# A change to a kernel

A Trainium2 kernel in raw Bass. Each change is traced through the code before it is run; then its result is given, and at the end why.

## The inputs

From the reference program:

~~~python
D_MODEL = 1024
BATCH = 1
SEQ = 256
DEPTH = 2
HEAD_DIM = 64
Q_BLOCK = 128
ROPE_THETA = 10000.0
NORM_EPS = 1e-6
A_HEADS = 8
A_KV_HEADS = 2
IDX_HEADS = 4
IDX_DIM = 64
DSA_TOPK = 256
B_HEADS = 8
B_KV_HEADS = 2
SWA_WINDOW = 128
C_HEADS = 8
C_KV_HEADS = 2
CMP_STRIDE = 16
CMP_LEN = 2 * CMP_STRIDE
CMP_HIDDEN = 128
SLC_BLOCK = 64
SLC_TOPN = 16
NSA_WINDOW = 512
D_HEADS = 8
Q_LORA = 256
KV_LORA = 128
NOPE_DIM = 64
ROPE_DIM = 32
V_DIM = 64
N_EVEN = (DEPTH + 1) // 2
N_ODD = DEPTH // 2
AB_SPLITS = (A_HEADS * HEAD_DIM, A_KV_HEADS * HEAD_DIM, A_KV_HEADS * HEAD_DIM, IDX_HEADS * IDX_DIM, IDX_DIM, IDX_HEADS, A_HEADS * HEAD_DIM, B_HEADS * HEAD_DIM, B_KV_HEADS * HEAD_DIM, B_KV_HEADS * HEAD_DIM, B_HEADS * HEAD_DIM)
AB_COLS = sum(AB_SPLITS)
AB_WIDTH = (A_HEADS + B_HEADS) * HEAD_DIM
CD_SPLITS = (C_HEADS * HEAD_DIM,) + (C_KV_HEADS * HEAD_DIM,) * 6 + (C_HEADS * 3, C_HEADS * HEAD_DIM, Q_LORA, KV_LORA, ROPE_DIM, D_HEADS * V_DIM)
DEPTH_2 = 1
N_MOD = 6
def setup_inputs(seed=0):
    out = dict(first_inputs(seed))
    for name, value in second_inputs(seed + 1).items():
        if name != "x":
            out[name + "_2"] = value
    return out
def setup_inputs(seed=0):
    import zlib
    import numpy as np
    out = dict(_drawn_inputs(seed))
    spreads = {}
    factors = {'a_qk_norm': 8.0,
     'a_kidx_norm': 3.982,
     'b_qk_norm': 8.0,
     'b_sinks': 64.0,
     'cd_norm': 4.69,
     'c_q_norm': 8.0,
     'c_k_norm': 8.0,
     'c_cmp_pe': 4.367,
     'd_q_lat_norm': 8.0,
     'd_kv_lat_norm': 7.853,
     'd_nope_norm': 8.0,
     'd_rope_norm': 8.0,
     'norm1_g_2': 40.739,
     'lambda_q1_2': 8.0,
     'lambda_k1_2': 8.0,
     'lambda_q2_2': 3.318,
     'lambda_k2_2': 8.0,
     'subln_g_2': 200.0,
     'pool_scale_2': 4.389,
     'norm2_g_2': 24.718,
     'b_router_group_2': 44.443,
     'b_router_expert_2': 48.363,
     'final_g_2': 25.505}
    for name, (base, spread) in spreads.items():
        noise = np.random.default_rng([zlib.crc32(name.encode()), seed]).standard_normal(out[name].shape)
        drawn = base * np.exp(spread * noise) if base else spread * noise
        out[name] = jnp.asarray(drawn.astype(out[name].dtype))
    for name, factor in factors.items():
        out[name] = (out[name] * factor).astype(out[name].dtype)
    return out
~~~

## The kernel

This version passes the check below. Parts that the changes do not touch are left out, as marked.

~~~python
import math
from contextlib import ExitStack
import numpy as np
import concourse.bass as bass
from concourse import mybir
P = 128
D = 1024
SEQ = 256
NT = SEQ // P
KD = D // P
HD = 64
NEG = -1.0e30
# ... lines 13 to 18 left out
CAP = 64
# ... lines 20 to 32 left out
def columns(order):
    at, out = 0, {}
    for name, _, n in order:
# ... lines 36 to 40 left out
CONST_SIZES = [("ident", P), ("cos64", NT * 64), ("sin64", NT * 64), ("cos32", NT * 32), ("sin32", NT * 32),
               ("ccos", 64), ("csin", 64), ("cosE", NT * 16), ("sinE", NT * 16), ("causal", P), ("band", P),
               ("cmpmask", NT * 16), ("rank", 8), ("fold", 64), ("before", P), ("iota", CAP)]
# ... lines 44 to 53 left out
CO, CO_N = offsets(CONST_SIZES)
# ... lines 55 to 61 left out
def build(nc, x, ab_w, ab_out_w, cd_w, cmp_w1, cmp_w2, uq_w, ukv_w, cd_out_w, ada_w, ada_b, in_w, pool_mt, pool_w,
# ... lines 63 to 66 left out
    with ctx:
# ... lines 68 to 93 left out
        hT = sb("hT", [P, KD, SEQ])
# ... lines 95 to 105 left out
        st = sb("st", [P, 64])
# ... lines 107 to 127 left out
        bank = [ctx.enter_context(nc.psum_tensor(f"bank{i}", [P, 512], F32)) for i in range(8)]
        MK = sb("MK", [P, NT, NE])
        PM = sb("PM", [P, NT, NE])
        crowd = sb("crowd", [P, 1], mybir.dt.int32)
# ... lines 132 to 138 left out
        ident = const("ident")
        scrA = PB[:, :, :].rearrange("p a n -> p (a n)")
        scrB = PTB[:, :, :, :].rearrange("p a b n -> p (a b n)")
        Dq = hT[:, :, :].rearrange("p k n -> p (k n)")[:, 0:1536].rearrange("p (t n) -> p t n", t=NT)
# ... lines 143 to 147 left out
        def ada_part(c):
            return QT[:, 13:15, :] if c < 7 else hT[:, 6:8, :]
# ... lines 150 to 208 left out
        hT_flat = hT[:, :, :].rearrange("p k n -> p (k n)")
# ... lines 210 to 244 left out
        def _(sp):
# ... lines 246 to 251 left out
            for i, (name, parts, _) in enumerate(chunks):
# ... lines 253 to 314 left out
            sp.wait_ge(*upto("flag", 1))
            crowded = sp.value_load(crowd[0:1, 0:1], min_val=0, max_val=1)
# ... lines 317 to 320 left out
            for t in range(NT):
                sp.wait_ge(*upto("out", t + 1))
                sp.dma_start(out[t * P:(t + 1) * P, :], X[:, t, :]).then_inc(sem("st"), 16)
            sp.wait_ge(*upto("st", 16 * NT))
# ... lines 325 to 330 left out
        def _(pool):
# ... lines 332 to 339 left out
        def _(act):
            def sumsq(src, dst, name, scratch):
                act.activation(scratch, src, ACT.Square, accum_out=dst).then_inc(sem(name), 1)
            def turned_rows(tag, t, col=None):
                act.wait_ge(*upto(tag + "_T", 2 * t + 1))
                ts = slice(t * P, (t + 1) * P)
                if col is None:
                    act.activation(hT[:, 0:4, ts], bank[4 + 2 * t][:, :].rearrange("p (k n) -> p k n", k=4), ACT.Copy)\
# ... lines 348 to 350 left out
                for k in range(4):
                    ins = act.activation(hT[:, k, ts], bank[4 + 2 * t][:, k * P:(k + 1) * P], ACT.Copy,
# ... lines 353 to 366 left out
            def squares_of_x(name, t):
                sumsq(X[:, t, :], st[:, t:t + 1], name + "_ss", Y[:, t, D:2 * D])
# ... lines 369 to 546 left out
            act.wait_ge(*upto("flag", 1))
            crowded = act.value_load(crowd[0:1, 0:1], min_val=0, max_val=1)
# ... lines 549 to 573 left out
        def _(v):
            count = {}
            def go(ins, name):
                ins.then_inc(sem(name), 1)
                count[name] = count.get(name, 0) + 1
# ... lines 579 to 582 left out
            def means(k, scale, rws=P, a=0):
                go(v.tensor_scalar(st2[0:rws, a:a + k], st[0:rws, a:a + k], scale, EPS, ALU.mult, ALU.add), "ms")
# ... lines 585 to 590 left out
            def turned_rows(tag, t, col=None):
                v.wait_ge(*upto(tag + "_T", 2 * t + 2))
                dst = hT[:, 4:8, t * P:(t + 1) * P]
# ... lines 594 to 648 left out
            def tab(name, t, n):
                a, _ = CO[name]
# ... lines 651 to 744 left out
            def latent_sums(t):
                v.wait_ge(*upto("d_sq", 2 * t + 2))
                sq = Dsq[:, t, 0:768].rearrange("p (h d) -> p h d", h=8)
                go(v.tensor_reduce(st[:, 0:8], sq[:, :, 0:64], AX.X, ALU.add), "dve")
                link(v.tensor_reduce(st[:, 8:16], sq[:, :, 64:96], AX.X, ALU.add))
                go(v.tensor_reduce(st[:, 16:24], heads(Dsq[:, t, 768:1280], 8), AX.X, ALU.add), "dve")
                link(v.tensor_scalar(st[:, 8:16], st[:, 8:16], 2.0, None, ALU.mult))
# ... lines 752 to 769 left out
            def heads_normed(t):
                v.wait_ge(*upto("esub_sq", t + 1))
                o = slice(4 * t, 4 * t + 4)
                link(v.tensor_reduce(st[:, o], heads(Y[:, t, 2048:2560], 4, 128), AX.X, ALU.add))
# ... lines 774 to 790 left out
            go(v.tensor_copy(identb[:, :], ident), "masks")
# ... lines 792 to 797 left out
            for t in range(NT):
                v.wait_ge(*upto("ab_sq", t + 1))
                link(v.tensor_reduce(st[:, 21 * t:21 * t + 21], heads(scratch[t][0][:, 0:1344], 21), AX.X, ALU.add))
# ... lines 801 to 819 left out
            def index_scores(t):
                return hT[:, t, 0:P * (t + 1)]
# ... lines 822 to 834 left out
            def topk_during(u):
                if u < 4:
# ... lines 837 to 843 left out
                    if u % 2:
                        K = P * (t + 1)
                        link(v.tensor_scalar(work, work, -2.0e38, NEG, ALU.is_gt, ALU.mult))
# ... lines 847 to 853 left out
            for t in range(NT):
                v.wait_ge(*upto("cd_sq", t + 1))
                sq, s0 = scratch[t][0], st[:, 15 * t:15 * t + 15]
# ... lines 857 to 909 left out
            link(v.tensor_reduce(st[0:N_CMP, 0:2], heads(kcv[0:N_CMP, 2, :], 2), AX.X, ALU.add))
# ... lines 911 to 933 left out
            for t in range(NT):
# ... lines 935 to 940 left out
                link(v.tensor_reduce(st[:, 0:8], pc[:, :, 0:N_CMP], AX.X, ALU.max))
                link(v.tensor_scalar(st[:, 0:8], st[:, 0:8], NEG * 1e-10, None, ALU.max))
                link(v.memset(pc[:, :, N_CMP:16], NEG))
                link(v.tensor_tensor(pc[:, :, 0:N_CMP], pc[:, :, 0:N_CMP], bc_dim(st[:, 0:8], 8, N_CMP), ALU.subtract), "c_shift")
                v.wait_ge(*upto("c_exp", t + 1))
                link(v.tensor_reduce(st[:, 8:16], pc[:, :, 0:N_CMP], AX.X, ALU.add))
                link(v.tensor_scalar(st[:, 8:16], st[:, 8:16], 1e-30, None, ALU.max))
                link(v.reciprocal(st[:, 16:24], st[:, 8:16]))
                link(v.tensor_tensor(st[:, 16:24], st[:, 16:24],
                                     gates[:, t, :].rearrange("p (h j) -> p h j", j=3)[:, :, 0], ALU.mult))
                v.wait_ge(*upto("c_pv", t + 1))
                link(v.tensor_tensor(heads(Y[:, t, 0:512], 8), heads(bank[6][:, :], 8), bc_dim(st[:, 16:24], 8), ALU.mult), "c_done")
# ... lines 953 to 998 left out
            def first_best(vals, n, hot, sc):
                link(v.tensor_reduce(st[:, 0:2], vals, AX.X, ALU.max))
                link(v.tensor_tensor(sc, vals, each(st[:, 0:2], n), ALU.is_equal))
                link(v.tensor_tensor(sc, sc, rank[:, 0:n].unsqueeze(1).to_broadcast([P, NT, n]), ALU.mult))
                link(v.tensor_reduce(st[:, 2:4], sc, AX.X, ALU.max))
                link(v.tensor_tensor(hot, sc, each(st[:, 2:4], n), ALU.is_equal))
# ... lines 1005 to 1007 left out
            lg, ghot = rt[:, :, 0, :], rt[:, :, 3, 0:4]
            first_best(lg[:, :, 0:4], 4, ghot, rt[:, :, 4, 4:8])
            link(v.tensor_tensor(rt[:, :, 1, 0:4], lg[:, :, 0:4], each(st[:, 0:2], 4), ALU.subtract), "r_g")
            el, masked = rt[:, :, 2, 0:8], rt[:, :, 0, 4:36].rearrange("p t (g e) -> p t g e", g=4)
            link(v.tensor_tensor(masked, masked, ghot.unsqueeze(3).to_broadcast([P, NT, 4, 8]), ALU.mult))
            link(v.tensor_reduce(el, masked.rearrange("p t g e -> p t e g"), AX.X, ALU.add))
            hot1, hot2 = rt[:, :, 3, 8:16], rt[:, :, 3, 16:24]
            first_best(el, 8, hot1, rt[:, :, 4, 8:16])
            link(v.scalar_tensor_tensor(out=rt[:, :, 4, 16:24], in0=hot1, scalar=REMOVED, in1=el, op0=ALU.mult, op1=ALU.add))
            link(v.tensor_tensor(el, el, each(st[:, 0:2], 8), ALU.subtract), "r_e")
            first_best(rt[:, :, 4, 16:24], 8, hot2, rt[:, :, 4, 24:32])
            def by_group(out, vals):
                return v.tensor_tensor(out[:, :, :].rearrange("p t (g e) -> p t g e", g=4),
                                       vals.unsqueeze(2).to_broadcast([P, NT, 4, 8]),
                                       ghot.unsqueeze(3).to_broadcast([P, NT, 4, 8]), ALU.mult)
            link(v.tensor_tensor(hot1, hot1, hot2, ALU.add))
            go(by_group(MK, hot1), "mk")
            v.wait_ge(*upto("r_ge", 2))
            v.wait_ge(*upto("r_ee", 1))
            link(v.tensor_tensor(hot2, hot1, el, ALU.mult))
            link(v.tensor_reduce(st[:, 4:6], hot2, AX.X, ALU.add))
            link(v.tensor_tensor(st[:, 4:6], st[:, 4:6], rt[:, :, 4, 0], ALU.mult))
            link(v.reciprocal(st[:, 6:8], st[:, 4:6]))
            link(v.tensor_tensor(hot2, hot2, each(st[:, 6:8], 8), ALU.mult))
            link(by_group(WT, hot2))
            iota = const("iota")
            def add_experts(t):
                v.wait_ge(*upto("gated", 2 * t + 2))
                v.tensor_tensor(X[:, t, :], X[:, t, :], yacc[t], ALU.add).then_inc(sem("res"), 1)
            def dense_experts():
                for t in range(NT):
                    v.memset(yacc[t], 0.0).then_inc(sem("yz"), 1)
                v.wait_ge(*upto("yz", NT))
                with v.Fori(0, NE) as e:
                    for c in range(FC):
                        v.wait_ge(*upto("hid_e", e * FC + (c + 1)))
                        v.tensor_tensor(hid[:, c, :], sig[:, c, :], bank[c][:, SEQ:2 * SEQ], ALU.mult).then_inc(sem("hid"), 1)
                    v.wait_ge(*upto("down_mm", e + 1))
                    for j in range(4):
                        t, c = j // 2, j % 2
                        a = yacc[t][:, 512 * c:512 * c + 512]
                        v.scalar_tensor_tensor(out=a, in0=bank[4 + j][:, :], scalar=WT[:, t, bass.ds(e, 1)], in1=a,
                                               op0=ALU.mult, op1=ALU.add).then_inc(sem("acc"), 1)
                v.wait_ge(*upto("acc", 4 * NE))
            def at(a, t, e):
                return a[:, t, bass.ds(e, 1)] if not isinstance(e, int) else a[:, t, e:e + 1]
            def select(i, first=False):
                if not first:
                    v.wait_ge(*upto("g_x", i * 2))
                for s in range(2):
                    for t in range(NT):
                        ins = v.tensor_scalar(SEL[:, t, CAP * s:CAP * s + CAP], iota, at(PM, t, i * 2 + s), None, ALU.is_equal)
                ins.then_inc(sem("g_sel"), 1)
            def spread(i, first=False):
                if not first:
                    v.wait_ge(*upto("g_swt", i))
                for s in range(2):
                    for t in range(NT):
                        ins = v.tensor_scalar(SW[:, t, CAP * s:CAP * s + CAP], iota, at(PM, t, i * 2 + s),
                                              at(WT, t, i * 2 + s), ALU.is_equal, ALU.mult)
                ins.then_inc(sem("g_sw"), 1)
            def hidden(e, first=False):
                v.wait_ge(*upto("g_sig", e + 1))
                if not first:
                    v.wait_ge(*upto("g_ht", e))
                v.tensor_tensor(HID, SIG, bank[1][:, 256:512], ALU.mult).then_inc(sem("g_hid"), 1)
            def outputs(e, s, i, first=False):
                v.wait_ge(*upto("g_down", e + 1))
                if not first and s == 0:
                    v.wait_ge(*upto("g_add", i))
                for c in range(2):
                    v.tensor_copy(YE[CAP * s:CAP * s + CAP, 512 * c:512 * c + 512], bank[2][CAP * c:CAP * c + CAP, :])\
                     .then_inc(sem("g_ye"), 1)
            def turned(i):
                v.wait_ge(*upto("g_swt", i + 1))
                v.tensor_copy(SWT, bank[3][:, 256:512].rearrange("p (t n) -> p t n", t=NT)).then_inc(sem("g_swc"), 1)
            v.wait_ge(*upto("mk", 1))
            v.wait_ge(*upto("place", 3))
            link(v.scalar_tensor_tensor(out=PM[:, :, :], in0=bank[2][:, 0:2 * NE].rearrange("p (t e) -> p t e", t=NT),
                                        scalar=1.0, in1=MK[:, :, :], op0=ALU.add, op1=ALU.mult))
            link(v.tensor_scalar(PM[:, :, :], PM[:, :, :], -1.0, None, ALU.add))
            select(0, True)
            link(v.tensor_reduce(st[:, 0:1], bank[2][:, 2 * NE:3 * NE], AX.X, ALU.max))
            go(v.tensor_scalar(crowd[:, :], st[:, 0:1], CAP + 0.5, None, ALU.is_gt), "flag")
            v.wait_ge(*upto("flag", 1))
            crowded = v.value_load(crowd[0:1, 0:1], min_val=0, max_val=1)
            with v.If(crowded == 0):
                hidden(0, True)
                select(1)
                outputs(0, 0, 0, True)
                hidden(1)
                spread(0, True)
                with v.Fori(1, NE // 2 - 1) as i:
                    outputs(i * 2 - 1, 1, i - 1)
                    turned(i - 1)
                    hidden(i * 2)
                    select(i + 1)
                    outputs(i * 2, 0, i)
                    hidden(i * 2 + 1)
                    spread(i)
                i = NE // 2 - 1
                outputs(NE - 3, 1, i - 1)
                turned(i - 1)
                hidden(NE - 2)
                spread(i)
                outputs(NE - 2, 0, i)
                hidden(NE - 1)
                turned(i)
                outputs(NE - 1, 1, i)
                for t in range(NT):
                    v.wait_ge(*upto("sums", t + 1))
                    for c in range(2):
                        cols = slice(512 * c, 512 * c + 512)
                        v.tensor_tensor(yacc[t][:, cols], bank[4 + 2 * t + c][:, :], MOD[:, 5, cols], ALU.mult)\
                         .then_inc(sem("gated"), 1)
                    add_experts(t)
            with v.Else():
                dense_experts()
                for t in range(NT):
                    for c in range(2):
                        cols = slice(512 * c, 512 * c + 512)
                        v.tensor_tensor(yacc[t][:, cols], yacc[t][:, cols], MOD[:, 5, cols], ALU.mult)\
                         .then_inc(sem("gated"), 1)
                    add_experts(t)
            for t in range(NT):
                v.wait_ge(*upto("fin_ss", t + 1))
                means(1, 1.0 / D, a=t)
                rooted()
                go(v.scalar_tensor_tensor(out=X[:, t, :], in0=X[:, t, :], scalar=rs[:, t:t + 1], in1=MOD[:, 0, :],
                                          op0=ALU.mult, op1=ALU.mult), "out")
        @block.tensor
        def _(pe):
            def transposes(tag, srcs, before=lambda j: None):
                for j, pieces in enumerate(srcs):
                    before(j)
                    if j >= 4:
                        pe.wait_ge(*upto(tag + ("_Tv" if j % 2 else "_Ta"), (j - 4) // 2 + 1))
                    at = 0
                    for src in pieces:
                        n = 1
                        for s in src.shape[1:]:
                            n *= s
                        ins = pe.transpose(bank[4 + j % 4][0:n, at:at + P], src, ident)
                        at += P
                    ins.then_inc(sem(tag + "_T"), 1)
            def turn_rows(tag, base, t):
                for half in range(2):
                    for k in range(4):
                        a = base + 4 * half + k
                        ins = pe.transpose(bank[4 + 2 * t + half][:, k * P:(k + 1) * P], Y[:, t, a:base + D:KD], ident)
                    ins.then_inc(sem(tag + "_T"), 1)
                pe.wait_ge(*upto(tag + "_Ta", t + 1))
                pe.wait_ge(*upto(tag + "_Tv", t + 1))
            def project(tag, total, rows_ready):
                for c in range(-(-total // 512)):
                    n = min(512, total - 512 * c)
                    if c > 0:
                        arrived(pe, f"{tag}{c}")
                    w = weights(f"{tag}{c}")[:, 0:KD * n].rearrange("p (k n) -> p k n", k=KD)
                    for t in range(NT):
                        j = 2 * c + t
                        if c == 0:
                            rows_ready(t)
                            arrived(pe, f"{tag}{c}")
                        if j >= 4:
                            pe.wait_ge(*upto(tag + ("_Pv" if t else "_Pa"), c - 1))
                        for k in range(KD):
                            ins = pe.matmul(bank[j % 4][:, 0:n], hT[:, k, t * P:(t + 1) * P], w[:, k, :],
# ... lines 1176 to 1223 left out
            def finish_unit(u, hi, c):
# ... lines 1225 to 1231 left out
                for kb in range(nb):
                    for h in range(4):
                        ins = pe.transpose(bank[4 + kb][:, h * P:(h + 1) * P],
                                           PB[:, u % 2, h * K + kb * P:h * K + kb * P + P], ident)
# ... lines 1236 to 1355 left out
            pe.transpose(bank[3][:, 0:N_CMP], kcv[0:N_CMP, 0, :], ident[0:N_CMP, 0:N_CMP]).then_inc(sem("kc_T"), 1)
# ... lines 1357 to 1368 left out
            for t in range(NT):
# ... lines 1370 to 1372 left out
                for half in range(2):
                    for h in range(4):
                        a = P * t + 64 * half + 16 * h
                        ins = pe.transpose(bank[4 + half][0:N_CMP, h * P:(h + 1) * P], scrA[:, a:a + N_CMP], ident)
                    ins.then_inc(sem("c_T"), 1)
                pe.wait_ge(*upto("c_Ta", 2 * t + 2))
                if t == 1:
                    pe.wait_ge(*upto("c_done", 1))
                for h in range(8):
                    ins = pe.matmul(bank[6][:, 64 * h:64 * h + 64], scrB[0:N_CMP, P * h:P * h + P],
                                    kcv[0:N_CMP, 1, 64 * (h // 4):64 * (h // 4) + 64], start=True, stop=True)
                ins.then_inc(sem("c_pv"), 1)
            pe.wait_ge(*upto("c_done", 2))
            attention(1)
            heads96 = [[src[:, t, 96 * h:96 * h + 96] for t in range(NT)] for src in (Dq, Dk) for h in range(8)]
            pe.wait_ge(*upto("d_scr", 2))
            transposes("dq", [sum(heads96[2 * i:2 * i + 2], []) for i in range(8)],
                       lambda j: pe.wait_ge(*upto("post", U0[2])) if j == 2 else None)
            pe.wait_ge(*upto("dq_Ta", 4))
            pe.wait_ge(*upto("dq_Tv", 4))
            attention(2, ada_during)
            def second_outputs(t):
                pe.wait_ge(*upto("post", U0[2] + 2 * t + 2))
                turn_rows("cdm", CD["zc"], t)
            project("cdout", D, second_outputs)
            project("win", 2048, normed_rows("e1", "e1x"))
            pe.wait_ge(*upto("e_rope", NT))
            kinds = [tr(128 * j) for j in range(8)]
            transposes("eq", [kinds[2 * i] + kinds[2 * i + 1] for i in range(4)])
            arrived(pe, "pool")
            pe.wait_ge(*upto("win_Pa", 4))
            pe.wait_ge(*upto("win_Pv", 4))
            pool_c = weights("pool")
            pmt = pool_c[:, 0:2048].rearrange("p (a n) -> p a n", a=8)
            for g in range(4):
                for jt in range(NT):
                    ins = pe.matmul(bank[g][:, 0:SEQ], Y[:, jt, 1536 + 128 * g:1664 + 128 * g], pmt[:, 4 * jt + g, :],
                                    start=(jt == 0), stop=(jt == NT - 1))
                ins.then_inc(sem("pool_d"), 1)
            pe.wait_ge(*upto("eq_Ta", 2))
            pe.wait_ge(*upto("eq_Tv", 2))
            pe.wait_ge(*upto("pool_dv", 4))
            for t in range(NT):
                for g in range(4):
                    ins = pe.matmul(bank[6 + t][:, 128 * g:128 * g + 128], QT[:, 8 + g, t * P:(t + 1) * P],
                                    pool_c[:, 2048 + 128 * g:2176 + 128 * g], start=True, stop=True)
                ins.then_inc(sem("pool_y"), 1)
            attention(3, ada_during)
            def third_outputs(t):
                if t == 1:
                    pe.wait_ge(*upto("ada_v", 12))
                pe.wait_ge(*upto("esub", t + 1))
                turn_rows("em", 0, t)
            project("wout", D, third_outputs)
            rows_ready = normed_rows("moe", "mx")
            for t in range(NT):
                rows_ready(t)
                pe.wait_ge(*upto("ld_r", 16))
                for k in range(KD):
                    ins = pe.matmul(bank[t][:, 0:36], hT[:, k, t * P:(t + 1) * P], RW[:, k, :],
                                    start=(k == 0), stop=(k == KD - 1))
                ins.then_inc(sem("route_mm"), 1)
            pe.wait_ge(*upto("r_e", 1))
            def expert(e, s, i, first):
                wg, wu, wd = [expert_weight(e, s, j) for j in range(3)]
                expert_landed(pe, e, s, i, 0)
                expert_landed(pe, e, s, i, 1)
                for c in range(FC):
                    if not first:
                        pe.wait_ge(*upto("hid", e * FC + (c - 3)))
                    for w, a in ((wg, 0), (wu, SEQ)):
                        for k in range(KD):
                            ins = pe.matmul(bank[c][:, a:a + SEQ], w(k)[:, c:512:FC], hT[:, k, :],
                                            start=(k == 0), stop=(k == KD - 1))
                    ins.then_inc(sem("gu_mm"), 1)
                expert_landed(pe, e, s, i, 2)
                if not first:
                    pe.wait_ge(*upto("acc", e * 4))
                for c in range(FC):
                    pe.wait_ge(*upto("hid", e * FC + (c + 1)))
                    for j in range(4):
                        ins = pe.matmul(bank[4 + j][:, :], hid[:, c, (j // 2) * P:(j // 2 + 1) * P],
                                        wd(c)[:, 512 * (j % 2):512 * (j % 2) + 512],
                                        start=(c == 0), stop=(c == FC - 1))
                ins.then_inc(sem("down_mm"), 1)
            pe.wait_ge(*upto("ones", 2))
            for b in range(4, 8):
                pe.matmul(bank[b][:, :], identb[:, :], zerob[:, :], start=True, stop=False)
            pe.wait_ge(*upto("mk", 1))
            before = const("before")
            pe.matmul(bank[2][:, 0:NE], before, MK[:, 0, :], start=True, stop=True).then_inc(sem("place"), 1)
            pe.matmul(bank[2][:, NE:2 * NE], before, MK[:, 1, :], start=True, stop=False)
            pe.matmul(bank[2][:, NE:2 * NE], ones, MK[:, 0, :], start=False, stop=True).then_inc(sem("place"), 1)
            pe.matmul(bank[2][:, 2 * NE:3 * NE], ones, MK[:, 0, :], start=True, stop=False)
            pe.matmul(bank[2][:, 2 * NE:3 * NE], ones, MK[:, 1, :], start=False, stop=True).then_inc(sem("place"), 1)
            def gather(i, half):
                pe.wait_ge(*upto("g_sel", i + 1))
                if half == 1:
                    pe.wait_ge(*upto("g_xc", i * 2 + 1))
                for k in range(4):
                    for t in range(NT):
                        ins = pe.matmul(bank[0][:, P * k:P * k + P], Y[:, t, 4 * half + k:D:KD], SEL[:, t, :],
                                        start=(t == 0), stop=(t == NT - 1))
                ins.then_inc(sem("g_x"), 1)
            def gate_up(e, s, i, first=False):
                expert_landed(pe, e, s, i, 0)
                pe.wait_ge(*upto("g_xc", i * 2 + 2))
                if not first:
                    pe.wait_ge(*upto("g_hid", e))
                for w, a in ((expert_weight(e, s, 0), 0), (expert_weight(e, s, 1), 256)):
                    if a:
                        expert_landed(pe, e, s, i, 1)
                    for k in range(KD):
                        wk = w(k).rearrange("p (f c) -> p f c", c=FC)
                        for h in range(2):
                            ins = pe.matmul(bank[1][CAP * h:CAP * h + CAP, a:a + 256], XG[:, k, CAP * s:CAP * s + CAP],
                                            wk[:, :, 2 * h:2 * h + 2], start=(k == 0), stop=(k == KD - 1))
                    ins.then_inc(sem("g_gu" if a else "g_gate"), 1)
            def turn_hidden(e, i, first=False):
                pe.wait_ge(*upto("g_hid", e + 1))
                if not first:
                    pe.wait_ge(*upto("g_hc", e))
                    if i is not None:
                        pe.wait_ge(*upto("g_swc", i))
                for j in range(2):
                    ins = pe.transpose(bank[3][:, P * j:P * j + P], HID[:, j:256:2], ident)
                ins.then_inc(sem("g_ht"), 1)
            def down(e, s, i, first=False):
                expert_landed(pe, e, s, i, 2)
                pe.wait_ge(*upto("g_hc", e + 1))
                if not first:
                    pe.wait_ge(*upto("g_ye", e * 2))
                wd = expert_weight(e, s, 2)
                for c in range(FC):
                    a = P * (c % 2) + CAP * (c // 2)
                    for h in range(2):
                        ins = pe.matmul(bank[2][CAP * h:CAP * h + CAP, :], HG[:, a:a + CAP],
                                        wd(c)[:, 512 * h:512 * h + 512], start=(c == 0), stop=(c == FC - 1))
                ins.then_inc(sem("g_down"), 1)
            def turn_spread(i, e):
                pe.wait_ge(*upto("g_sw", i + 1))
                pe.wait_ge(*upto("g_hc", e))
                for t in range(NT):
                    ins = pe.transpose(bank[3][:, 256 + P * t:256 + P * t + P], SW[:, t, :], ident)
                ins.then_inc(sem("g_swt"), 1)
            def add_outputs(i, quarters=range(4), last=False):
                pe.wait_ge(*upto("g_swc", i + 1))
                pe.wait_ge(*upto("g_ye", i * 4 + 4))
                for q in quarters:
                    ins = pe.matmul(bank[4 + q][:, :], SWT[:, q // 2, :], YE[:, 512 * (q % 2):512 * (q % 2) + 512],
                                    start=False, stop=last)
                    if last and q % 2:
                        ins.then_inc(sem("sums"), 1)
                if quarters[-1] == 3 and not last:
                    ins.then_inc(sem("g_add"), 1)
            def stage(e, s, i, first=False, last=False):
                pair = s == 0 and not first
                if pair:
                    turn_spread(i - 1, e)
                gate_up(e, s, i, first and s == 0)
                if pair:
                    add_outputs(i - 1, range(0, 3))
                if s == 1 and not last:
                    gather(i + 1, 0)
                turn_hidden(e, i if pair else None, first and s == 0)
                if pair:
                    add_outputs(i - 1, range(3, 4))
                if s == 1 and not last:
                    gather(i + 1, 1)
                down(e, s, i, first and s == 0)
            for half in range(2):
                gather(0, half)
            pe.wait_ge(*upto("flag", 1))
            crowded = pe.value_load(crowd[0:1, 0:1], min_val=0, max_val=1)
            with pe.If(crowded == 0):
                stage(0, 0, 0, first=True)
                stage(1, 1, 0, first=True)
                stage(2, 0, 1)
                stage(3, 1, 1)
                with pe.Fori(2, NE // 2 - 1) as i:
                    stage(i * 2, 0, i)
                    stage(i * 2 + 1, 1, i)
                i = NE // 2 - 1
                stage(NE - 2, 0, i)
                stage(NE - 1, 1, i, last=True)
                turn_spread(i, NE)
                add_outputs(i, last=True)
            with pe.Else():
                expert(0, 0, 0, True)
                expert(1, 1, 0, False)
                expert(2, 0, 1, False)
                expert(3, 1, 1, False)
                with pe.Fori(2, NE // 2) as i:
                    for s in range(2):
                        expert(i * 2 + s, s, i, False)
def shape_constants():
    f = np.float32
    def tables(pos, dim, theta):
        inv = np.power(f(theta), -np.arange(0, dim, 2, dtype=f) / f(dim)).astype(f)
        ang = pos.astype(f)[:, None] * inv[None, :]
        c, s = np.cos(ang), np.sin(ang)
        return np.concatenate([c, c], 1).astype(f), np.concatenate([-s, s], 1).astype(f)
    def tiles(a):
        return a.reshape(NT, P, -1).transpose(1, 0, 2).reshape(P, -1)
    pos = np.arange(SEQ)
    c = {"ident": np.eye(P, dtype=f), "rank": np.broadcast_to(8.0 - np.arange(8), (P, 8))}
    c64, s64 = tables(pos, 64, 10000.0)
    c32, s32 = tables(pos, 32, 10000.0)
    cE, sE = tables(pos, 16, 500000.0)
    c["cos64"], c["sin64"], c["cos32"], c["sin32"] = tiles(c64), tiles(s64), tiles(c32), tiles(s32)
    c["cosE"], c["sinE"] = tiles(cE), tiles(sE)
    n = np.arange(N_CMP)
    cc, cs = tables(n * 16 + 31, 64, 10000.0)
    c["ccos"], c["csin"] = (np.concatenate([a, np.zeros((P - N_CMP, 64), f)]) for a in (cc, cs))
    q, k = np.arange(P)[:, None], np.arange(P)[None, :]
    c["before"] = np.where(q < k, 1.0, 0.0)
    q64, k64 = np.arange(P)[:, None], np.arange(64)[None, :]
    c["fold"] = np.where(k64 == q64 // 64 * 32 + q64 % 32, 1.0, 0.0)
    c["iota"] = np.broadcast_to(np.arange(CAP), (P, CAP))
    c["causal"] = np.where(k > q, NEG, 0.0)
    c["band"] = np.where(k <= q, NEG, 0.0)
    m = np.zeros((SEQ, 16))
    m[:, :N_CMP] = np.where(n[None, :] * 16 + 31 > pos[:, None], NEG, 0.0)
    c["cmpmask"] = tiles(m)
    packed = np.concatenate([np.asarray(c[name], f) for name, _ in CONST_SIZES], axis=1)
    mt = np.zeros((P, NT * 4, SEQ), f)
    for g, w in enumerate((2, 4, 8, 16)):
        left = w // 2
        full = np.zeros((SEQ, SEQ))
        for p in range(SEQ):
            lo, hi = max(p - left, 0), min(p + w - left, SEQ)
            full[lo:hi, p] = 1.0 / (hi - lo)
            full[p, p] -= 1.0
        for jt in range(NT):
            mt[:, 4 * jt + g, :] = full[jt * P:(jt + 1) * P]
    return np.ascontiguousarray(packed), mt
def kernel(**inputs):
    import concourse.bacc as bacc
    from concourse.bass_utils import run_bass_kernel_spmd
    a = {k: np.asarray(v) for k, v in inputs.items()}
    def permuted(w, order):
        return np.ascontiguousarray(np.concatenate([w[:, o:o + n] for _, o, n in order], axis=1))
    def row(v):
        return np.broadcast_to(np.asarray(v).reshape(1, -1), (P, np.asarray(v).size))
    ab, b, c = a["a_qk_norm"][0], a["b_qk_norm"][0], a["c_k_norm"][0]
    w1 = a["c_cmp_w1"][0].reshape(2, 32, 64, 128).transpose(0, 2, 1, 3).reshape(P, 32, 128)
    s = {"ab_col": a["ab_norm"][0].reshape(P, KD), "cd_col": a["cd_norm"][0].reshape(P, KD),
         "qlat_col": a["d_q_lat_norm"][0].reshape(P, 2), "kvlat_col": a["d_kv_lat_norm"][0].reshape(P, 1),
         "gain_ab": row(np.concatenate([ab[0], b[0], ab[1], b[1], a["a_kidx_norm"][0]])),
         "gain_cd": row(np.concatenate([a["c_q_norm"][0], c[1], c[2]])),
         "gain_kc": row(c[0]), "gain_kr": row(a["d_rope_norm"][0, 1]),
         "gain_dq": row(np.concatenate([a["d_nope_norm"][0, 0], a["d_rope_norm"][0, 0]])),
         "gain_dk": row(a["d_nope_norm"][0, 1]), "sinks": row(a["b_sinks"][0]),
# ... lines 1626 to 1631 left out
    arrays = {
# ... lines 1633 to 1641 left out
        "smalls": np.concatenate([s[name] for name, _ in SMALL_SIZES], axis=1)}
# ... lines 1643 to 1652 left out
~~~

## The check

Each version is built for the chip and then run in the instruction-level simulator with its race detector on. The run must end, and the outputs must be finite and agree with the reference within bounds. A version can fail by a data race, a semaphore race, a deadlock, NaN or inf, wrong values, a read of memory that it has not written, or a refusal by the build. The simulator fills memory that was never written with NaN and refuses most reads of bytes that still belong to an earlier tile.

## Change 1, to the kernel above

~~~diff
--- before.py
+++ after.py
@@ -1088,7 +1088,7 @@
             link(v.tensor_scalar(PM[:, :, :], PM[:, :, :], -1.0, None, ALU.add))
             select(0, True)
             link(v.tensor_reduce(st[:, 0:1], bank[2][:, 2 * NE:3 * NE], AX.X, ALU.max))
-            go(v.tensor_scalar(crowd[:, :], st[:, 0:1], CAP + 0.5, None, ALU.is_gt), "flag")
+            go(v.tensor_scalar(crowd[:, :], st[:, 0:1], 0.5, None, ALU.is_gt), "flag")
             v.wait_ge(*upto("flag", 1))
             crowded = v.value_load(crowd[0:1, 0:1], min_val=0, max_val=1)
             with v.If(crowded == 0):
~~~

### Trace

1. The diff has one hunk. In the vector queue, the threshold of `v.tensor_scalar(crowd[:, :], st[:, 0:1], CAP + 0.5, None, ALU.is_gt)` drops from 64.5 to 0.5. It touches `crowd` (int32, [P, 1]) and the same `flag` increment. No buffer, bank, shape or semaphore count changes directly. The value decides the branches on `crowded` on SP, ACT, vector and PE.

2. What value results? `bank[2][:, 2*NE:3*NE]` is `ones` times `MK[:, 0]` plus `ones` times `MK[:, 1]`, the token count per expert. `link(v.tensor_reduce(... AX.X, ALU.max))` takes the largest. `hot1 + hot2` marks experts for every one of 256 tokens, so the maximum is far above 0.5. `crowd` is 1 on every run, within `max_val=1`. The immediate is an ordinary fp32 scalar, so the instruction stays legal. Every printed `If(crowded == 0)` now takes its `Else`.

3. Do the engines agree? PE, vector, SP and ACT each wait on `flag` at 1 and load `crowd[0:1, 0:1]`. All read the same word after its write. The SP and ACT branch bodies are left out.

4. Does the dense arithmetic match? `expert` computes gate and up from `hT` for all 256 tokens. The vector multiplies by `sig`, and the down product enters `yacc` scaled by `WT[:, t, e]`. `by_group(WT, hot2)` gives zero for unchosen experts, so the sum over 32 experts (four groups of eight) is the routed sum without any capacity. `Else` then multiplies by `MOD[:, 5, cols]` and adds to X, as the sparse path does. Values agree up to rounding.

5. Loop by hand, with FC as four (banks 0 to 3 are `bank[c]`). Expert 0 needs no `hid` wait. Expert 1, c=0 waits `hid` >= 1, so bank 0 has been read by the vector's product. Expert 16, c=2 waits 63, which is expert 15's c=2. Expert 31, c=3 waits 124, expert 30's last. For banks 4 to 7, expert 1 waits `acc` 4, expert 16 waits 64 and expert 31 waits 124. These counts close the bank reuse.

6. Can `hid` be overwritten early? The vector leaves iteration e only after `down_mm` reaches e+1, which follows the down matmuls reading `hid`. That closes it. Is the accumulator read too early on the vector itself? The next trip's `down_mm` requires PE to have passed `acc` e*4, so the earlier writes are complete. The first trip is covered by `yz` at NT, the end by `acc` at 4*NE = 128.

7. Does the zero group in banks 4 to 7 disturb the dense sums? PE issues `start=True, stop=False` there, then expert 0 uses `start=(c == 0)`. The Trainium skill's PSUM page states that a first matmul clears the written bits and overwrites, so on the chip the zeros do not matter. Bank 2 held the counts; the linked PM read and linked reduction finish before `flag`, and PE waits on `flag`.

8. What about the unconditional gather? `gather(0, 1)` waits `g_xc` >= 1, so one copy must be made on either branch or ahead of it; no vector line increments `g_xc`. After it PE may write bank 0 in `expert(0, 0, 0, True)`, with only `flag` and weight landings awaited. If ACT also copies the second half before branching, does anything order that read with the write? `expert` has no wait on `g_xc` 2. Whether that copy stands before ACT's branch or inside its sparse arm is left out, so this remains an exposure and not a shown fault.

9. Do `yacc` memsets collide with the gather's reads of Y columns 0 to 1023 or SEL? The definition of `yacc` is left out, and no overlap is shown. `hid` is first written after `hid_e`, behind PE's gate matmuls and thus behind the gather in program order.

10. The tail: `Else` increments `gated` four times, and `add_experts` waits 2 then 4. `res` reaches 2, as on the sparse path. Of the semaphores left low, `sums` and `g_add` have printed waiters only inside the sparse arms. No printed wait is orphaned.

11. The forecast is a pass through the dense fallback: it is complete, its counts close, and its result has no capacity limit. The riskiest new access is expert 0's write to bank 0 after the second gather half; no printed line closes it against a possible ACT copy, so a data race is the leading alternative. The reuse in later trips is closed by `pe.wait_ge(*upto("hid", e * FC + (c - 3)))`.

Verdict before the run: it passes the check (chance of passing: 66 in 100).

### Result

The version failed with a data race.

~~~text
PsumBankConflict: PSUM bank conflict (core 0): PE WRITE(bank0) and the earlier Activation READ(bank0) both use PSUM bank 0, partitions 0-31, and nothing orders them: the earlier instruction is Activation instruction #236 and engine PE is only synchronized with Activation instructions through #235.
Prior Instruction I-766 : ACT Activation wait:S[s_g_x]>=2 out=[dt.float32@QT_set+512:[[4096, 128], [1, 512]]] in=[dt.float32@bank0_set:[[512, 128], [1, 512]], 0, 1, 0] func=ActivationFunctionType.Copy  update:S[s_g_xc]++1
Current Instruction I-4599 :  PE Matmult wait:S[s_slot4]>=144 out=[dt.float32@bank0_set:[[512, 128], [1, 256]]] in=[dt.float32@hT_set:[[2048, 128], [1, 256]], dt.float32@ring3_set:[[4096, 128], [4, 128]]] start_tensor_calc=True stop_tensor_calc=False tile_size=(128, 128) tile_position=(0, 0) 
~~~

## Why change 1 failed

Another version passed the same check. Against the failing version:

~~~diff
--- before.py
+++ after.py
@@ -1088,7 +1088,7 @@
             link(v.tensor_scalar(PM[:, :, :], PM[:, :, :], -1.0, None, ALU.add))
             select(0, True)
             link(v.tensor_reduce(st[:, 0:1], bank[2][:, 2 * NE:3 * NE], AX.X, ALU.max))
-            go(v.tensor_scalar(crowd[:, :], st[:, 0:1], 0.5, None, ALU.is_gt), "flag")
+            go(v.tensor_scalar(crowd[:, :], st[:, 0:1], CAP + 0.5, None, ALU.is_gt), "flag")
             v.wait_ge(*upto("flag", 1))
             crowded = v.value_load(crowd[0:1, 0:1], min_val=0, max_val=1)
             with v.If(crowded == 0):
@@ -1458,6 +1458,10 @@
             pe.wait_ge(*upto("ones", 2))
             for b in range(4, 8):
                 pe.matmul(bank[b][:, :], identb[:, :], zerob[:, :], start=True, stop=False)
+            def keep_clock(n):
+                for _ in range(n):
+                    pe.matmul(bank[3][:, :], ident, hT[:, 0:2, :], start=True, stop=True)
+            keep_clock(1)
             pe.wait_ge(*upto("mk", 1))
             before = const("before")
             pe.matmul(bank[2][:, 0:NE], before, MK[:, 0, :], start=True, stop=True).then_inc(sem("place"), 1)
@@ -1540,6 +1544,7 @@
                 if s == 1 and not last:
                     gather(i + 1, 1)
                 down(e, s, i, first and s == 0)
+            keep_clock(0)
             for half in range(2):
                 gather(0, half)
             pe.wait_ge(*upto("flag", 1))
~~~

The threshold 0.5 makes `crowd` 1 whenever any expert has a token, so the run takes the `Else` arms. On PE, `gather(0, 1)` waits `g_xc` at `i * 2 + 1` = 1, writes `bank[0]` again and raises `g_x` to 2. Activation I-766 waits `s_g_x` >= 2, copies 512 columns out of bank 0 and raises `g_xc` to 2.

In the dense arm PE goes to `expert(0, 0, 0, True)`. Its `c` = 0 matmul writes `bank[c][:, a:a + SEQ]`, bank 0. It waits for weights (`s_slot4` >= 144 in I-4599), and `if not first` skips the `hid` wait. The `flag` wait orders PE behind the vector engine, not behind this copy. So nothing orders I-4599 after I-766.

In the sparse arm `gate_up` has `pe.wait_ge(*upto("g_xc", i * 2 + 2))`, which is 2 for `i` = 0. Hunk 1 restores `CAP + 0.5`, so the tested input goes back to that arm. The `Else` arm still lacks the wait: the repair hides the fault.

The rule comes from the message and the Trainium skill's PSUM page: a PE write and an engine read of one bank and quadrant must be ordered. The chip does not arbitrate; an overlap raises `PSUM_COLLISION` and can corrupt the read. That is a real hazard, though weight-landing time may avoid it; not run on a chip.

The trace in hindsight. Step 8 found the exact pair, and its "this remains an exposure and not a shown fault" was fair, because the copy's place on Activation was left out; the error lies in the weight that step 11 gave it. Two printed lines pointed further. The sparse arm's first use waits `g_xc` at 2, so a second copy is part of the protocol. And `gather(0, half)` runs both halves before PE loads `crowded`, so the second gather write to bank 0 stands in the dense path anyway, with no later `g_xc` wait in `expert`. The exact position of the copy was not printed; a race deserved more than the weight of an alternative.

Step 11 ranked a pass above it, and its "its counts close" is false for expert 0's first write to bank 0. Step 5's claim that counts close bank reuse holds between experts, but not for expert 0's first write. Step 6's counts stand; step 7's bank 2 argument through `flag` does not extend to bank 0.

To carry over. When a change sends a run into a rarely taken branch, check the first write to each PSUM bank there against every reader started before the branch, and look in the sibling branch for a wait that this one lacks.
